# A change to a kernel

A Trainium2 kernel in raw Bass. Each change is traced through the code before it is run; then its result is given, and at the end why.

## The inputs

From the reference program:

~~~python
D_MODEL = 1024
BATCH = 1
SEQ = 512
DEPTH = 2
D_MIX = D_MODEL
D_CONV = D_MIX // 4
D_LRU = D_MIX // 4
D_ATTN = D_MIX // 2
CONV_KERNEL = 31
LRU_HEADS = 4
LRU_HEAD_DIM = D_LRU // LRU_HEADS
LRU_CONV = 4
LRU_C = 8.0
HEAD_DIM = 64
N_Q_HEADS = D_ATTN // HEAD_DIM
N_KV_HEADS = 2
GQA_REP = N_Q_HEADS // N_KV_HEADS
KV_DIM = N_KV_HEADS * HEAD_DIM
WINDOW = 128
BLOCK = 128
REL_BUCKETS = 32
REL_MAX_DIST = 128
D_FF = 2816
ALPHA = (2.0 * DEPTH) ** 0.25
BETA = (8.0 * DEPTH) ** -0.25
LN_EPS = 1e-5
D_IN = 2 * D_CONV + 2 * D_LRU + D_ATTN + 2 * KV_DIM
DEPTH_2 = 1
CTX_LEN = 256
GRID_W = 64
CHUNK = 128
ROWS_PER_CHUNK = CHUNK // GRID_W
EPS = 1e-6
SSD_HEAD_DIM = 64
SSD_HEADS = D_MODEL // SSD_HEAD_DIM
SSD_WIDTH = SSD_HEADS * SSD_HEAD_DIM
SSD_GROUPS = 4
SSD_STATE = 128
SSD_CONV = 3
DT_MIN = 0.001
DT_MAX = 0.1
GN = SSD_GROUPS * SSD_STATE
N_XBC = SSD_WIDTH + 2 * GN
N_SCAN = N_XBC + 2 * SSD_HEADS
MLP_WIDTH = D_MODEL
MLP_GROUP_DIM = 128
N_EXPERTS = 16
def setup_inputs(seed=0):
    out = dict(first_inputs(seed))
    for name, value in second_inputs(seed + 1).items():
        if name != "x":
            out[name + "_2"] = value
    return out
def setup_inputs(seed=0):
    import zlib
    import numpy as np
    out = dict(_drawn_inputs(seed))
    spreads = {}
    factors = {'lru_bx': 8.0, 'attn_sinks': 6.59, 'c_ctx_2': 2.76, 'd_skip_2': 8.0}
    for name, (base, spread) in spreads.items():
        noise = np.random.default_rng([zlib.crc32(name.encode()), seed]).standard_normal(out[name].shape)
        drawn = base * np.exp(spread * noise) if base else spread * noise
        out[name] = __import__('jax').numpy.asarray(drawn.astype(out[name].dtype))
    for name, factor in factors.items():
        out[name] = (out[name] * factor).astype(out[name].dtype)
    return out
~~~

## The kernel

This version passes the check below. Parts that the changes do not touch are left out, as marked.

~~~python
import concourse.bass as bass
from concourse import mybir
from contextlib import ExitStack
import numpy as np
def first_block_program(nc, d, mem):
    f32 = mybir.dt.float32
    ALU, ACT, AX = mybir.AluOpType, mybir.ActivationFunctionType, mybir.AxisListType
    ALPHA = (2.0 * 2) ** 0.25
    L, KT, FT, T = 2, 8, 22, 512
    HEADS, WIN = 8, 128
    SLOTS, HT, HK = 4, T // 2, FT // 2
    ctx = ExitStack()
    with ctx:
        arena, psum, scratch = mem["arena"], mem["psum"], mem["scratch"]
# ... lines 15 to 136 left out
        consts, x_tr, par_tr, par_ok, e_mm, e_ok, y_exp, y_in, lam_ok = map(sem, (
            "consts", "x_tr", "par_tr", "par_ok", "e_mm", "e_ok", "y_exp", "y_in", "lam_ok"))
# ... lines 139 to 186 left out
        def _(sp):
# ... lines 188 to 246 left out
            for l in range(L):
# ... lines 248 to 250 left out
                sp.wait_ge(consts, 1)
# ... lines 252 to 285 left out
        def _(pool):
# ... lines 287 to 302 left out
            pool.sem_inc(consts, 1)
# ... lines 304 to 358 left out
        def _(pe):
            pe.sem_inc(set_free[0], 1)
            pe.wait_ge(consts, 1)
# ... lines 362 to 367 left out
                                      x_tok[:, t, k * 128:(k + 1) * 128], ident)
                mm.then_inc(x_tr, 1)
            pe.wait_ge(rows_in, 16 * 11)
            pe.wait_ge(more_rows, 16 * (11 * (L - 1) + 9))
            for l in range(L):
                pe.transpose(psum[:, 4, l * 132:l * 132 + 70], rows[0:70, 2 * l, :], ident[0:70, 0:70])
                mm = pe.transpose(psum[:, 4, l * 132 + 70:l * 132 + 132], rows[0:62, 2 * l + 1, :],
                                  ident[0:62, 0:62])
            pe.transpose(psum[:, 4, 264:376], rows[0:112, 4, :], ident[0:112, 0:112])
            mm = pe.transpose(psum[:, 4, 376:424], rows[0:48, 5, :], ident[0:48, 0:48])
            mm.then_inc(par_tr, 1)
            pe.wait_ge(oh_in, 32)
            pe.matmul(psum[0:HEADS, 5, 0:WIN], relb[0:32, :], onehot[0:32, :], start=True, stop=True)\
              .then_inc(e_mm, 1)
            def keep_clock(b, n):
                for _ in range(n):
                    pe.matmul(bank(b), onesD, row_of.rearrange("p g c -> p (g c)"), start=True, stop=True)
            def norm_centre(n):
                pe.wait_ge(acc_ready, n + 1)
                pe.matmul(bank(NORM_AT[n]), ones768, acc, start=True, stop=True).then_inc(centre_done, 1)
            def norm_stats(n):
                at = NORM_AT[n]
                def small(b, tile, start, stop):
                    for g in range(4):
                        mm = pe.matmul(psum[32 * g:32 * g + 32, at + b, 0:128], onesD[:, 0:32],
                                       tile[:, g * 128:g * 128 + 128], start=start, stop=stop)
                    return mm
                for k in range(6):
                    if k % 2 == 0:
                        pe.wait_ge(sq_ready, n * 5 + k // 2 + 1)
                    small(2, xT[:, k, :], k == 0, False)
                keep_clock(at + 3, 2 if n % 3 == 1 else 4)
                pe.wait_ge(diff_ready, n * 4 + 4)
                pe.matmul(bank(at + 1), onesD, rT[:, 6, :], start=True, stop=False)
                pe.matmul(bank(at + 1), onesD, rT[:, 7, :], start=False, stop=True).then_inc(delta_done, 1)
                small(3, rT[:, 6, :], True, False)
                small(3, rT[:, 7, :], False, True).then_inc(delta_done, 1)
                for k in (6, 7):
                    pe.wait_ge(sq_ready, n * 5 + k - 2)
                    mm = small(2, xT[:, k, :], False, k == 7)
                mm.then_inc(var_done, 1)
                keep_clock(2 if n % 3 == 1 else 4 - at, 1)
                pe.wait_ge(rstd_small, n + 1)
                for g in range(4):
# ... lines 412 to 418 stand in the diff
                pe.wait_ge(ada_in, 16 * a + 16)
                if a == 0:
                    pe.wait_ge(silu_ok, 1)
                pe.wait_ge(set_free[(q + 1) % 2], f * 8 + 7 + (q + 1) // 2)
                for h in range(2):
                    for g in range(4):
                        mm = pe.matmul(psum[32 * g:32 * g + 32, b, 0:256], silu_c[:, 4 * h + g, :],
                                       ada_slot[:, 4 * h + g, :], start=(h == 0), stop=(h == 1))
                mm.then_inc(ada_mm, 1)
            def ada_columns():
                pe.wait_ge(ada_rows_in, 64 * 24)
                for h in range(2):
                    for g in range(4):
                        mm = pe.matmul(psum[:, set_at(3, 0) + 1, 48 * h:48 * h + 48],
                                       ada_rows[0:48, g, h * 128:h * 128 + 128], ident[0:48, 0:48],
                                       start=(g == 0), stop=(g == 3))
                mm.then_inc(ada_tr, 1)
            RAW = (B11, B21, B22)
            def products(b0, wv, sv, k, right, first, last, sums_of=None, only=None):
                left = ((0, 0, wv[:, 0, k, 0, :], B11), (0, HT, wv[:, 1, k, 0, :], B21),
                        (3, 0, sv[:, 2, k, :], B22), (1, 0, sv[:, 1, k, :], T2),
                        (1, HT, wv[:, 1, k, 1, :], T4), (2, 0, sv[:, 0, k, :], T1),
                        (2, HT, wv[:, 0, k, 1, :], T3))
                for i, (b, c, w, x) in enumerate(left):
                    if only is not None and (x in RAW) != only:
                        continue
                    if i == 3 and sums_of is not None:
                        pe.wait_ge(xs_ready, sums_of)
                    mm = pe.matmul(psum[:, b0 + b, c:c + HT], w, right(x), start=(first and c == 0),
                                   stop=last, skip_group_check=True)
                return mm
            def fine_product(b0, w, extra, x, fine, first):
                w = w.rearrange("p f (d k c) -> p f d k c", d=2, c=128)
                extra = extra.rearrange("p s (k c) -> p s k c", c=128)
                for n in range(7):
                    for k in range(2):
                        left, right = ((w[:, 0, 1, k, :], x(2 + k, 0)), (extra[:, 1, k, :], fine[:, 2, k, :]),
                                       (w[:, 1, 1, k, :], fine[:, 3, k, :]), (extra[:, 0, k, :], fine[:, 0, k, :]),
                                       (w[:, 0, 0, k, :], x(k, 0)), (w[:, 1, 0, k, :], fine[:, 1, k, :]),
                                       (extra[:, 2, k, :], x(2 + k, 1)))[n]
                        mm = pe.matmul(psum[:, b0 + n // 4, n % 4 * 128:n % 4 * 128 + 128], left, right,
                                       start=(first and k == 0 and n % 4 == 0), stop=False, skip_group_check=True)
                return mm
            def plain_product(b, w, x, first):
# ... lines 463 to 594 left out
            def mixer(l):
# ... lines 596 to 645 left out
                pe.sem_inc(gw_used, 1)
# ... lines 647 to 691 left out
        def _(act):
# ... lines 693 to 711 left out
            act.wait_ge(consts, 1)
# ... lines 713 to 724 left out
            act.wait_ge(consts, 1)
# ... lines 726 to 883 left out
        def _(dve):
# ... lines 885 to 1173 left out
            def mixer(l):
# ... lines 1175 to 1229 left out
                dve.sem_inc(diff_ready, 1)
# ... lines 1231 to 1244 left out
            dve.sem_inc(set_free[1], 1)
# ... lines 1246 to 1279 left out
def second_mixer_program(nc, d, mem):
# ... lines 1281 to 1288 left out
    with ctx:
        arena, psum = mem["arena"], mem["psum"]
# ... lines 1291 to 1335 left out
        same_head = xw[:, 0, 512:544]
        dt_part, dt_part_c = xw[:, 1, 0:T], xw[:, 1, T:T + C]
        state = [place(NT, 1024) for _ in range(2)]
        scan_at = cursor[0]
        df, db, cf, cb = (place(2, 4, CH) for _ in range(4))
        before = arena[:, scan_at:scan_at + 4096]
        c_tok = before[:, 0:2048].rearrange("p (a b) -> p a b", b=1024)
        sq_c = before[:, 2048:4096].rearrange("p (a b) -> p a b", b=C)
        xbc_c = before[:, 0:12 * C].rearrange("p (a b) -> p a b", b=C)
        sq_l = x_tok.rearrange("p a b -> p (a b)").rearrange("p (a b) -> p a b", b=T)
        v_tok = arena[:, b_tok_at:b_tok_at + NT * 1024].rearrange("p (a b) -> p a b", b=1024)
        uT = res
        sgu = state[1].rearrange("p a b -> p (a b)").rearrange("p (a b) -> p a b", b=T)
        sq_y = xbc[:, 0:8, :]
        x_flat = x_tok.rearrange("p a b -> p (a b)")
        merged = x_flat.rearrange("p (a b) -> p a b", b=T)
        tail = xbc[:, 8:16, :].rearrange("p a b -> p (a b)")
        ln_w, ln_b, bs_bc = tail[:, 0:1024], tail[:, 1024:2048], tail[:, 2048:3072]
        ws_T = tail[:, 3072:4096].rearrange("p (g i) -> p g i", g=8)
        sq_v = x_flat[:, 1024:2048]
        mixed = x_flat[:, 2048:3072].rearrange("p (s t) -> p s t", s=2)
        z_s = df.rearrange("p s h i -> p s (h i)")
        z_early = arena[:, wsum_at + 3072:wsum_at + 5120].rearrange("p (s t) -> p s t", t=T)
        def z_at(n):
            return z_early[:, n, :] if n < 4 else z_s[:, n % 2, :]
        rs_y = db.rearrange("p s h i -> p s (h i)")
        rs_y2 = cb.rearrange("p s h i -> p s (h i)")
        v_sum, v_var = place(NT), place(NT)
        ws_in = place(8, 128)
        HT = T // 2
        wsum = [arena[:, wsum_at + 1536 * i:wsum_at + 1536 * (i + 1)].rearrange("p (s k c) -> p s k c", s=3, c=128)
                for i in range(2)]
        blocks = [arena[:, scan_at + 1280 * i:scan_at + 1280 * (i + 1)].rearrange("p (b t) -> p b t", t=HT)
                  for i in range(4)]
        assert wsum_at + 3072 <= scan_at and scan_at + 5120 <= mem["size"]
        def four_sums(flat):
            return flat.rearrange("p (c k h t) -> p c k h t", c=2, k=4, h=2)
        xm_sum = four_sums(state[0].rearrange("p a b -> p (a b)"))
        y_sum = four_sums(arena[:, b_tok_at:b_tok_at + 4096])
        sgu_sum = four_sums(tail)
        merged_sum = four_sums(xbc_flat[:, 0:4096])
        T1, B11, T3, B21, B22, T2, T4 = range(7)
        PN1, PCB, PSN, PCW = 64, 80, 96, 112
        def bank(b):
# ... lines 1380 to 1386 stand in the diff
                 "ea_ready fb_ready ff_ready cc_ready pb_ready m_ready y_done y_used ln_in ws_in_s "
                 "vh_done vh_free res_out res_back v_gelu v_mean v_sq v_std v_ok ws_tr ws_ok u_ok mix_done mix_used y_sq gvar_done gstd y_ok "
                 "z_ok sums_ok xm_sums y_sums sgu_sums merged_sums first_ok collected0 collected1 sig_ok").split()
        s = {n: sem(n) for n in names}
        w_ready = [sem("w_ready0"), sem("w_ready1")]
        bank_free = [sem("bank_free0"), sem("bank_free1")]
        unit_done = s["unit_done"]
        LAT0, CTX, LAT1, UA, VP, UB, ZP, MERGE, WO = 0, 2, 8, 14, 16, 18, 20, 24, 32
        JOINT = 2 * MERGE
        KINDS = (("w_in_2", GA), ("w_in_2", GB), ("w_pa_2", 0), ("w_pb_2", 0))
        slots = ring + [arena[:, wsum_at + 3072:wsum_at + 5120]]
        assert wsum_at + 5120 <= xm_at
        joint_in = [sem("joint_in0"), sem("joint_in1"), sem("joint_in2")]
        dead = ((xm_at, xm_at + 2048), (xm_at + 24576, xm_at + 26624), (xm_at + 4096, xm_at + 6144),
                (xm_at + 20480, xm_at + 22528), (xm_at + 12288, xm_at + 14336), (xm_at + 28672, xm_at + 30720))
        mem["slots_from"] = xm_at
        mem["expert_slots"] = [arena[:, at:at + 2048].rearrange("p (r c) -> p r c", r=2) for two in dead for at in two]
        mem["expert_in"] = [nc.alloc_semaphore(f"expert_in{i}") for i in range(len(mem["expert_slots"]))]
        assert b_tok_at == xm_at + 20480 and scan_at == xm_at + 32768
        def w_blocks(u):
            return slots[(u + 2) % 3].rearrange("p (d k f c) -> p d k f c", d=2, k=4, f=2)
        block = ctx.enter_context(nc.Block())
        @block.sync
        def _(sp):
            def slot_free(pair, side):
                sp.wait_ge(unit_done, 2 * pair + side + 1)
            def tiles(w):
                return w.rearrange("(k p) c -> p k c", p=128)
            def load(side, cols, sources):
                if len(sources) == 1:
                    to = ring[side][:, 0:KT * cols].rearrange("p (k c) -> p k c", c=cols)
                    for h in range(2):
                        sp.dma_start(to[:, 4 * h:4 * h + 4, :], tiles(sources[0](512 * h, 512)))\
                          .then_inc(w_ready[side], 16)
                else:
                    to = ring[side].rearrange("p (k c) -> p k c", c=cols)
                    for h in range(2):
                        sp.dma_start(to[:, KT * h:KT * h + KT, :], tiles(sources[h](0, 1024)))\
                          .then_inc(w_ready[side], 16)
            def of(name, c0, i, step, width):
                return lambda r, n: d[name][0, r:r + n, bass.ds(i * step + c0, width)]
            def single(pair0, n, c0, name="w_in_2"):
                with sp.Fori(0, n) as i:
                    for side in range(2):
# ... lines 1431 to 1433 left out
            sp.dma_start(c_tok, d["ctx_2"][0].rearrange("(t p) n -> p t n", p=128)).then_inc(s["ctx_in"], 16)
            sp.dma_start(w_dt, tiles(d["w_in_2"][0, :, 2048:2080])).then_inc(s["wdt_in"], 16)
            sp.dma_start(d_all, d["d_skip_2"][0].partition_broadcast(128)).then_inc(s["small_in"], 16)
            sp.dma_start(dt_bias, d["dt_bias_2"][0].rearrange("a h -> (a h)").partition_broadcast(128))\
              .then_inc(s["small_in"], 16)
            sp.dma_start(a_neg, d["a_log_2"][0].rearrange("a h -> (a h)").partition_broadcast(128))\
              .then_inc(s["small_in"], 16)
            sp.dma_start(ws_in, d["w_s_2"][0].rearrange("g i j -> i g j")).then_inc(s["ws_in_s"], 16)
            single(LAT0 + 1, 1, 256)
            single(CTX, 6, 0)
            single(LAT1, 6, 512)
            sp.wait_ge(s["xml_ready"], KT)
            sp.dma_start(d["res_scratch"], res).then_inc(s["res_out"], 16)
            single(UA, 2, UC)
            for n in range(4):
                slot_free(VP + n // 2, n % 2)
                load(n % 2, 256, [of("w_in_2", VC + 256 * n, 0, 0, 256)])
            single(UB, 2, UC + 512)
            single(ZP, 3, ZC)
            sp.wait_ge(s["y_used"], 16)
            for to, name in ((ln_w, "sgu_ln_w_2"), (ln_b, "sgu_ln_b_2")):
                sp.dma_start(to, d[name][0].partition_broadcast(128)).then_inc(s["ln_in"], 16)
            sp.dma_start(bs_bc, d["b_s_2"][0].rearrange("g i -> (g i)").partition_broadcast(128))\
              .then_inc(s["ln_in"], 16)
            def joint_load(u, name, c0):
                if u:
                    sp.wait_ge(unit_done, JOINT + u)
                else:
                    sp.wait_ge(s["xbc_ready"], 12 + 16)
                    sp.wait_ge(s["z_ok"], 4)
                to = w_blocks(u).rearrange("p d k f c -> p d k (f c)")
                for half in range(2):
                    sp.dma_start(to[:, half, :, :], tiles(d[name][0, 512 * half:512 * half + 512, c0:c0 + 256]))\
                      .then_inc(joint_in[(u + 2) % 3], 16)
            joint_load(0, "w_in_2", GA)
            single(ZP + 3, 1, ZC + 768)
            for u in range(1, 16):
                name, c0 = KINDS[u % 4]
                joint_load(u, name, c0 + u // 4 * 256)
            sp.wait_ge(s["mix_used"], 8)
            sp.wait_ge(s["res_out"], 16)
            sp.dma_start(res, d["res_scratch"]).then_inc(s["res_back"], 16)
            early = mem["expert_slots"]
            for u in range(16, 20):
                joint_load(u, "w_o_2", (u - 16) * 256)
                if u < 19:
                    sp.wait_ge(unit_done, JOINT + u)
                    for n in range(4 * (u - 16), 4 * (u - 16) + 4):
                        name, j, e = ("w_gate_2", "w_up_2")[n // KT], n % KT // 2, n % 2
                        src = d[name][0, e, j * 256:(j + 1) * 256, :]
                        sp.dma_start(early[n], src.rearrange("(p r) c -> p r c", r=2)).then_inc(mem["expert_in"][n], 16)
# ... lines 1485 to 1490 stand in the diff
            for g in range(4):
                pool.memset(row_of[32 * g:32 * g + 1, g, :], 1.0)
            pool.drain()
            pool.sem_inc(s["ones_ok"], 1)
            pool.memset(pad_l, 0.0)
            pool.memset(pad_c, 0.0)
            pool.drain()
            pool.sem_inc(s["pads_ok"], 1)
            pool.memset(ones1, 1.0)
            pool.memset(ones256, 1.0 / 256)
            pool.memset(tri_f, 1.0)
            pool.memset(tri_b, 1.0)
            pool.memset(mask_f, 0.0)
            pool.memset(mask_b, 0.0)
            pool.memset(state[0], 0.0)
            pool.memset(state[1], 0.0)
            pool.drain()
            for m, fill, sign in ((tri_f, 0.0, 1), (tri_b, 0.0, -1), (mask_f, -1e30, 1), (mask_b, -1e30, -1)):
                pool.affine_select(out=m, in_=m, compare_op=ALU.is_ge, fill=fill, base=0,
                                   pattern=[[sign, 128]], channel_multiplier=-sign)
            pool.drain()
            pool.sem_inc(s["consts"], 1)
            for n in range(NT * G):
                c, g, b = n // G, n % G, n % 2
                ct = xbc[:, CM + g, c * CH:(c + 1) * CH].unsqueeze(1).to_broadcast([128, 4, CH])
                pool.wait_ge(s["ea_ready"], n + 1)
                pool.tensor_tensor(cf[:, b, :, :], cf[:, b, :, :], ct, ALU.mult)
                pool.tensor_tensor(cb[:, b, :, :], cb[:, b, :, :], ct, ALU.mult).then_inc(s["cc_ready"], 1)
                pool.wait_ge(s["fb_ready"], n + 1)
                dtb = dt[:, c, H + 4 * g:H + 4 * g + 4].unsqueeze(2).to_broadcast([128, 4, CH])
                pool.tensor_tensor(db[:, b, :, :], db[:, b, :, :], dtb, ALU.mult).then_inc(s["pb_ready"], 1)
        steps = ([(0, NT + c, 0, 0) for c in range(NC)] + [(1, NT + c, 3, 3) for c in reversed(range(NC))])
        steps_l = [(0, c, c, c + 1) for c in range(3)] + [(1, c, c, c - 1) for c in (3, 2, 1)]
        def st_banks(k):
            return (2, 3) if k % 2 == 0 else (6, 7)
        @block.tensor
        def _(pe):
            pe.sem_inc(unit_done, 2)
            pe.sem_inc(bank_free[0], 1)
            pe.sem_inc(bank_free[1], 1)
            def wait_unit(pair, side):
                pe.wait_ge(w_ready[side], pair * 32 + 32)
                pe.wait_ge(bank_free[side], pair + 1)
            def small_mean(b, tile, groups, start, stop):
# ... lines 1535 to 1543 left out
            def keep_clock(b, n):
                for _ in range(n):
                    pe.matmul(bank(b), onesD, res[:, 0, :], start=True, stop=True)
# ... lines 1547 to 1559 left out
            def units(pair0, n, x, width):
                with pe.Fori(0, n) as i:
                    for side in range(2):
                        wait_unit(i + pair0, side)
                        for k in range(KT):
                            mm = pe.matmul(psum[:, side, 0:width], ring[side][:, k * 128:(k + 1) * 128],
                                           x[:, k, :], start=(k == 0), stop=(k == KT - 1))
                        mm.then_inc(unit_done, 1)
            def cumulate(t0, n, call):
                pe.wait_ge(s["dt_ok"], call)
                for t in range(t0, t0 + n):
                    pe.matmul(psum[:, 5, t * 64:t * 64 + 16], tri_f, dta[:, t, 0:16], start=True, stop=True)
                    pe.matmul(psum[:, 5, t * 64 + 16:t * 64 + 32], tri_b, dta[:, t, 16:32], start=True, stop=True)
                    mm = pe.matmul(psum[:, 5, t * 64 + 32:t * 64 + 64], ones1, dta[:, t, :], start=True, stop=True)
                mm.then_inc(s["cum_done"], 1)
            def to_tokens(x, n, round0, x_count):
                pe.wait_ge(s["xbc_ready"], x_count)
                for r in range(3 * n):
                    if round0 + r >= 2:
                        pe.wait_ge(s["tr_used"], round0 + r - 1)
                    c, part = r // 3, r % 3
                    for q in range(4):
                        mm = pe.transpose(psum[:, 6 + r % 2, q * 128:(q + 1) * 128],
                                          x[:, 4 * part + q, c * CH:(c + 1) * CH], ident)
                    mm.then_inc(s["tr_done"], 1)
                pe.wait_ge(s["tr_used"], round0 + 3 * n)
            def unit(m, x, ready=None):
                side = m % 2
                wait_unit(m // 2, side)
                for k in range(KT):
                    if ready is not None:
                        pe.wait_ge(ready, k + 1)
                    mm = pe.matmul(bank(side), ring[side][:, k * 128:(k + 1) * 128], x[:, k, :],
                                   start=(k == 0), stop=(k == KT - 1))
                mm.then_inc(unit_done, 1)
            def states(k0, some, unit0=None):
                for k, (way, t, _, _) in enumerate(some, k0):
                    pe.wait_ge(s["xw_ready"], k + 1)
                    if k >= 2:
                        pe.wait_ge(s["st_used"], k - 1)
                    for g in range(G):
                        mm = pe.matmul(psum[:, st_banks(k)[g // 2], (g % 2) * 256:(g % 2) * 256 + 256],
                                       b_tok[:, t % NT, g * 128:(g + 1) * 128],
                                       xw[:, k % 2, g * 256:(g + 1) * 256], start=True, stop=True)
# ... lines 1604 to 1616 stand in the diff
            pe.wait_ge(s["ctx_in"], 16)
            for j, b in enumerate((2, 3, 6, 7)):
                for k in (2 * j, 2 * j + 1):
                    for t in range(NC):
                        at = (k % 2) * C + t * 128
                        mm = pe.transpose(psum[:, b, at:at + 128], c_tok[:, t, k * 128:(k + 1) * 128], ident)
                mm.then_inc(s["ctx_tr"], 1)
            unit(1, xm)
            for k in range(KT):
                pe.wait_ge(s["sqc_ready"], k + 1)
                mm = small_mean(2, sq_c[:, k, :], 2, k == 0, k == KT - 1)
            mm.then_inc(s["varc_done"], 1)
            unit(2, xm)
            pe.wait_ge(s["rootc_ok"], 1)
            spread(3, rstd_c, 2, s["spreadc"])
            unit(3, xm)
            pe.wait_ge(s["wdt_in"], 16)
            partial_dt(6, xm, T)
            pe.wait_ge(s["xmc_ready"], KT)
            partial_dt(7, xm_c, C).then_inc(s["dt_part_done"], 1)
            units(CTX, 1, xm_c, C)
            raw_dt()
            units(CTX + 1, 5, xm_c, C)
            pe.wait_ge(s["consts"], 1)
            cumulate(0, NT + NC, 1)
            units(LAT1, 2, xm, T)
            to_tokens(xbc_c, NC, 0, 4 + 12)
            units(LAT1 + 2, 2, xm, T)
            states(0, steps[:2])
            units(LAT1 + 4, 1, xm, T)
            states(2, steps[2:])
            units(LAT1 + 5, 1, xm, T)
            to_tokens(xbc, NT, 3 * NC, 12 + 16)
            states(4, steps_l, UA * 2)
            pe.wait_ge(s["st_used"], 10)
            pe.wait_ge(bank_free[0], VP + 1)
            pe.wait_ge(bank_free[1], VP + 1)
            def bcasts(n):
                c, g, b = n // G, n % G, n % 2
                if n >= 2:
                    pe.wait_ge(s["ff_ready"], n - 1)
                    pe.wait_ge(s["m_ready"], n - 1)
                    pe.wait_ge(s["y_used"], n - 1)
                chunk = slice(c * CH, (c + 1) * CH)
# ... lines 1661 to 1736 left out
            mix(0)
            mix(1)
            unit(ZP * 2 + 6, xm)
            mix(2)
            mix(3)
            unit(ZP * 2 + 7, xm)
            group_var(2)
            for g in range(4, 8):
                mix(g)
            pe.wait_ge(bank_free[0], MERGE + 1)
            pe.wait_ge(bank_free[1], MERGE + 1)
            def joint_unit(u, x, x_sum):
                m = u % 2
                wv, sv, b0 = w_blocks(u), wsum[m], 4 * m
                for k in range(4):
                    if u == 2:
                        pe.wait_ge(s["y_sums"], k + 1)
                    if u == 16:
                        pe.wait_ge(s["merged_sums"], k + 1)
                    if u == 0 and k == 2:
                        group_var(3)
                    right = {B11: x[:, k, 0:HT], B21: x[:, k + 4, 0:HT], B22: x[:, k + 4, HT:],
                             T1: x_sum[:, 0, k, 0, :], T3: x_sum[:, 0, k, 1, :],
                             T2: x_sum[:, 1, k, 0, :], T4: x_sum[:, 1, k, 1, :]}
                    for b, c, w, xb in ((0, 0, wv[:, 0, k, 0, :], B11), (0, HT, wv[:, 1, k, 0, :], B21),
                                        (3, 0, sv[:, 2, k, :], B22), (1, 0, sv[:, 1, k, :], T2),
                                        (1, HT, wv[:, 1, k, 1, :], T4), (2, 0, sv[:, 0, k, :], T1),
                                        (2, HT, wv[:, 0, k, 1, :], T3)):
                        mm = pe.matmul(psum[:, b0 + b, c:c + HT], w, right[xb], start=(k == 0 and c == 0),
                                       stop=(k == 3), skip_group_check=True)
                mm.then_inc(unit_done, 1)
            for u in range(20):
                pe.wait_ge(s["sums_ok"], u + 1)
                if u == 0:
                    pe.wait_ge(s["xm_sums"], 4)
                elif u == 1:
                    pe.wait_ge(s["mix_used"], 8)
                    pe.wait_ge(s["gstd"], 4)
                else:
                    pe.wait_ge(s["collected0" if u % 2 == 0 else "collected1"], u // 2)
                if u == 3:
                    pe.wait_ge(s["sgu_sums"], 4)
                if u >= 16:
# ... lines 1780 to 1785 stand in the diff
                for k in range(KT):
                    act.wait_ge(n_ready, k + 1)
                    act.activation(dst[:, k, :], dst[:, k, :], ACT.Identity, bias=mod[:, k, which:which + 1])\
                       .then_inc(out_ready, 1)
            def scan_units(pair0, n, pad, width, dst, tile0=0):
                act.wait_ge(s["pads_ok"], 1)
                with act.Fori(0, n) as i:
                    for side in range(2):
                        act.wait_ge(unit_done, (i + pair0) * 2 + side + 3)
                        act.copy(pad[:, side, 1:1 + width], psum[:, side, 0:width]).then_inc(bank_free[side], 1)
                    for side in range(2):
                        act.wait_ge(s["conv_done"], (i + pair0) * 2 + side + 1)
                        act.activation(dst[:, bass.ds(i * 2 + (tile0 + side), 1), :].rearrange("p a b -> p (a b)"),
                                       cv[:, side, 0:width], ACT.Silu,
                                       bias=params[:, bass.ds(i * 2 + (PCB + tile0 + side), 1)])\
                           .then_inc(s["xbc_ready"], 1)
            def softplus_exp(call, t0, n):
                act.wait_ge(s["dt_abs"], call)
                act.activation(dt_y[:, t0:t0 + n, :], dt_y[:, t0:t0 + n, :], ACT.Exp).then_inc(s["dt_exp"], 1)
            def decays(call, t0, n):
                act.wait_ge(s["ac_ready"], call)
                act.activation(w_end[:, t0:t0 + n, :], w_end[:, t0:t0 + n, :], ACT.Exp)
                act.activation(c_dec[:, t0:t0 + n, :], c_dec[:, t0:t0 + n, :], ACT.Exp).then_inc(s["w_ready2"], 1)
            def token_copies(n, round0):
                for r in range(3 * n):
                    act.wait_ge(s["tr_done"], round0 + r + 1)
                    c, part = r // 3, r % 3
                    to = x_tok[:, c, part * 512:(part + 1) * 512] if part < 2 else b_tok[:, c, :]
                    act.copy(to, bank(6 + r % 2)).then_inc(s["tr_used"], 1)
            for k in range(0, KT, 2):
                act.activation(sq_l[:, k, :], res[:, k, :], ACT.Square).then_inc(s["sql_act"], 1)
            act.wait_ge(s["varl_done"], 1)
            act.activation(rstd, psum[:, 5, 0:128], ACT.Sqrt, bias=eps6).then_inc(s["stdl_ready"], 1)
            add_shift(xm, 0, s["nl_ready"], s["xml_ready"])
            c_flat = c_in.rearrange("p a b -> p (a b)")
            for j, b in enumerate((2, 3, 6, 7)):
                act.wait_ge(s["ctx_tr"], j + 1)
                act.copy(c_flat[:, j * 512:(j + 1) * 512], bank(b))
            act.drain()
            for k in range(KT):
                act.activation(sq_c[:, k, :], c_in[:, k, :], ACT.Square).then_inc(s["sqc_ready"], 1)
            scan_units(LAT0, 1, pad_l, T, xbc)
            act.wait_ge(s["varc_done"], 1)
# ... lines 1829 to 1833 left out
            act.wait_ge(s["small_in"], 48)
            act.activation(a_neg, a_neg, ACT.Exp).then_inc(s["a_exp"], 1)
# ... lines 1836 to 1873 left out
            for n in range(NT * G):
# ... lines 1875 to 1892 left out
                if n == 8:
                    act.drain()
                    act.sem_inc(s["v_gelu"], 1)
# ... lines 1896 to 1920 left out
            for u in range(20):
                act.wait_ge(unit_done, JOINT + u + 3)
                act.copy(blocks[u % 4][:, 4, :], psum[:, 4 * (u % 2), 0:HT]).then_inc(s["first_ok"], 1)
                if u < 16 and u % 4 < 2:
                    act.wait_ge(s["collected0" if u % 2 == 0 else "collected1"], u // 2 + 1)
# ... lines 1926 to 1928 left out
        def _(dve):
# ... lines 1930 to 1944 left out
            dve.sem_inc(s["rootl_ok"], 1)
            normalise(res, xm, rstd, 0, s["spreadl"], 4, T, s["nl_ready"])
            dve.memset(rstd_c, 0.0)
            dve.wait_ge(s["ones_ok"], 1)
            dve.tensor_reduce(same_head, ident.rearrange("p (g h) -> p h g", h=32), AX.X, ALU.add)
            dve.sem_inc(s["zero_ok"], 1)
# ... lines 1951 to 2028 left out
            dve.sem_inc(s["rootc_ok"], 1)
# ... lines 2030 to 2035 left out
            dve.sem_inc(s["dt_part_ok"], 1)
            dve.wait_ge(s["a_exp"], 1)
# ... lines 2038 to 2047 left out
            dve.wait_ge(s["consts"], 1)
# ... lines 2049 to 2159 left out
            def collect(u):
# ... lines 2161 to 2170 left out
                dve.tensor_tensor(out[:, 2:4, :], out[:, 3:4, :].to_broadcast([128, 2, HT]), ps[:, 3:5, :],
                                  ALU.add).then_inc(s["collected0" if m == 0 else "collected1"], 1)
# ... lines 2173 to 2244 left out
def experts_program(nc, d, mem):
# ... lines 2246 to 2250 left out
    with ctx:
        arena, psum = mem["arena"], mem["psum"]
# ... lines 2253 to 2310 left out
        s = {n: mem["sem"]("e_" + n) for n in (
            "consts const_in ws_ready sq_act sq_dve router_in part_done part_ok shift_done var_done std_ready root_ok "
# ... lines 2313 to 2327 left out
            sp.dma_start(pair_rows, d["pair_selector"]).then_inc(s["const_in"], 16)
            def load(n):
                q, u = n // UNITS, n % UNITS
                name, j, e = ("w_gate_2", "w_up_2", "w_down_2")[u // KT], u % KT // 2, u % 2
                src = d[name][0, 2 * q + e, j * 256:(j + 1) * 256, :]
                sp.dma_start(ring[n % SLOTS], src.rearrange("(p r) c -> p r c", r=2)).then_inc(w_ready[n % SLOTS], 16)
            sp.wait_ge(s["var_done"], 1)
            load(12)
            load(13)
            sp.wait_ge(s["tok_ok"], 2 * NT)
            load(16)
            load(17)
            for t in range(NT):
                sp.wait_ge(s["xf_ok"], t + 1)
                sp.dma_start(xf_dram[t * 128:(t + 1) * 128, :], xf_tok[:, t, :]).then_inc(s["xf_out"], 16)
            sp.wait_ge(s["xf_out"], 16 * NT)
            load(14)
            load(15)
            for n in range(SLOTS, UNITS * PAIRS):
                sp.wait_ge(s["unit_used"], used(n - SLOTS))
                load(n)
            last = UNITS * PAIRS - SLOTS + (2 - UNITS * PAIRS) % SLOTS
            sp.wait_ge(s["unit_used"], used(last))
            sp.dma_start(final_w, d["final_norm_w_2"].partition_broadcast(128)).then_inc(s["final_in"], 16)
            for t in range(NT):
                sp.wait_ge(s["out_ok"], t + 1)
                sp.dma_start(d["out"][0, t * 128:(t + 1) * 128, :], out_tok[:, t, :]).then_inc(s["out_done"], 16)
            sp.wait_ge(s["out_done"], 16 * NT)
        @block.gpsimd
        def _(pool):
            pool.memset(onesD, 1.0 / 1024)
            pool.memset(w_scaled, 0.0)
            pool.memset(ones_row, 1.0)
            pool.memset(eps6, 1e-6)
            pool.drain()
            pool.sem_inc(s["consts"], 1)
            pool.wait_ge(s["xf_out"], 16 * NT)
            for q in range(PAIRS):
                pool.wait_ge(s["token_ok"], q + 1)
                if q:
                    pool.wait_ge(s["xg_tr"], 2 * q)
                pool.indirect_dma_start(xg_tok, None, xf_dram,
                                        bass.IndirectOffsetOnAxis(ap=index[:, 0:1], axis=0))\
                    .then_inc(s["gather_in"], 16)
# ... lines 2372 to 2378 stand in the diff
                        pe.wait_ge(s["tok_ok"], r - 1)
                    for k in range(4):
                        out = psum[:, 6 + r % 2, k * 128:(k + 1) * 128]
                        if r < 2 * NT:
                            mm = pe.transpose(out, res[:, 4 * (r % 2) + k, (r // 2) * 128:(r // 2 + 1) * 128], ident)
                        else:
                            col = mod[:, 40 + 4 * (r % 2) + k, 0:1]
# ... lines 2386 to 2391 stand in the diff
                    mm = pe.matmul(psum[32 * g:32 * g + 32, 5, 0:128], onesD[:, 0:32],
                                   squares[:, k, g * 128:g * 128 + 128], start=(k == 0), stop=(k == KT - 1))
            mm.then_inc(s["var_done"], 1)
            pe.wait_ge(s["ws_ready"], 1)
            for j in range(2):
                for g in range(4):
                    mm = pe.matmul(psum[32 * g:32 * g + 32, 2, :], w_scaled[:, 4 * j + g, :], res[:, 4 * j + g, :],
                                   start=(j == 0), stop=(j == 1))
            mm.then_inc(s["part_done"], 1)
            for k in range(KT):
                mm = pe.matmul(psum[:, 3, 0:E], mod[:, 24 + k, 0:1].to_broadcast([128, 128]), w_router[:, k, :],
                               start=(k == 0), stop=(k == KT - 1))
            mm.then_inc(s["shift_done"], 1)
            pe.wait_ge(s["root_ok"], 1)
            pe.transpose(psum[:, 1, 0:128], root, ident).then_inc(s["root_tr"], 1)
            pe.wait_ge(s["part_ok"], 1)
            for t in range(NT):
                mm = pe.matmul(psum[:, 4, t * E:(t + 1) * E], logit_part[:, t * 128:(t + 1) * 128],
                               same_expert[:, 0:E], start=True, stop=True)
            mm.then_inc(s["logit_done"], 1)
            to_rows(range(2, 4))
            pe.wait_ge(s["aff_ok"], 1)
            for t in range(NT):
                mm = pe.transpose(psum[0:E, 0, t * 128:(t + 1) * 128], aff[:, t, :], ident)
            mm.then_inc(s["affT_done"], 1)
            to_rows(range(4, 2 * NT + 2))
            for r in range(2):
                for h in range(2):
                    for w, x in enumerate((nscale, mod[:, 24:32, 0])):
                        mm = pe.matmul(psum[64 * h:64 * h + 64, 5, 8 * w + r:8 * w + 8:2], ident[:, r::2], x[:, h::2],
                                       start=True, stop=True, skip_group_check=True)
            mm.then_inc(s["perm_done"], 1)
            def keep_clock(n):
# ... lines 2425 to 2431 stand in the diff
                pe.matmul(psum[:, 1, :], pair_rows[:, q, :], aff_rows, start=True, stop=True)\
                  .then_inc(s["gates_done"], 1)
            def gathered(q):
                pe.wait_ge(s["gather_in"], 16 * q + 16)
                for k in range(KT):
                    mm = pe.transpose(psum[:, 2 + k // 4, (k % 4) * 128:(k % 4 + 1) * 128],
                                      interleaved(xg_tok, k), ident)
                    if k % 4 == 3:
                        mm.then_inc(s["xg_tr"], 1)
            def both_experts(bank0, x, n, j):
                for e in range(2):
                    pe.wait_ge(w_ready[(n + e) % SLOTS], landed(n + e))
                for r in range(2):
                    k = 2 * j + r
                    for half in range(2):
                        for e in range(2):
                            mm = pe.matmul(psum[64 * e:64 * e + 64, bank0 + half, :], x[:, k, 64 * e:64 * e + 64],
                                           ring[(n + e) % SLOTS][:, r, half * 512:(half + 1) * 512],
                                           start=(k == 0), stop=(k == KT - 1))
                mm.then_inc(s["unit_used"], 2)
            def put_back(q, m, bank):
                if m < 2:
                    pe.wait_ge(s["y_free"], 2 * q + m + 1)
                t, half = m // 2, m % 2
                pe.matmul(psum[:, bank, :], scatters[:, q % 3, t * 128:(t + 1) * 128],
                          y[:, half * 512:(half + 1) * 512], start=True, stop=True)\
                  .then_inc(s["sc_done"], 1)
            def put_back_after(q, m):
                if m >= 2:
                    pe.wait_ge(s["res_ok"], 8 * q + m - 1)
                elif q:
                    pe.wait_ge(s["res_ok"], 8 * q)
                put_back(q, m, 4 + m % 2)
            def pair(q):
                pe.wait_ge(s["xg_act"], q + 1)
                pe.wait_ge(s["xg_dve"], q + 1)
                for u in range(0, 2 * KT, 2):
                    both_experts(2 * (u // KT), xg, UNITS * q + u, u % KT // 2)
                    if q and u in (2, 4, 6, 8):
                        put_back_after(q - 1, (u - 2) // 2)
                    if u == 10 and q + 1 < PAIRS:
                        pe.wait_ge(s["silu_ok"], q + 1)
                        rows_of(q + 1)
# ... lines 2475 to 2500 left out
            keep_clock(6)
# ... lines 2502 to 2509 left out
        def _(act):
            for k in range(0, KT, 2):
                act.activation(squares[:, k, :], res[:, k, :], ACT.Square).then_inc(s["sq_act"], 1)
            act.wait_ge(s["consts"], 1)
# ... lines 2514 to 2562 left out
        def _(dve):
# ... lines 2564 to 2571 left out
            dve.wait_ge(s["consts"], 1)
# ... lines 2573 to 2579 left out
            dve.sem_inc(s["root_ok"], 1)
# ... lines 2581 to 2583 left out
            dve.sem_inc(s["rstd_ok"], 1)
# ... lines 2585 to 2616 left out
            dve.wait_ge(s["consts"], 1)
# ... lines 2618 to 2714 left out
        mem = {"arena": ctx.enter_context(nc.sbuf_tensor("arena", [128, size], f32)),
               "psum": ctx.enter_context(nc.psum_tensor("psum", [128, 8, 512], f32)),
               "scratch": scratch, "size": size}
# ... lines 2718 to 2740 left out
~~~

## The check

Each version is built for the chip and then run in the instruction-level simulator with its race detector on. The run must end, and the outputs must be finite and agree with the reference within bounds. A version can fail by a data race, a semaphore race, a deadlock, NaN or inf, wrong values, a read of memory that it has not written, or a refusal by the build. The simulator fills memory that was never written with NaN and refuses most reads of bytes that still belong to an earlier tile.

## Change 1, to the kernel above

~~~diff
--- before.py
+++ after.py
@@ -412,7 +412,7 @@
                     mm = pe.matmul(psum[:, at + 3, g * 128:g * 128 + 128], row_of[:, g, :], rstd,
                                    start=True, stop=True)
                 mm.then_inc(rstd_done, 1)
-                keep_clock(2 if n % 3 == 1 else 4 - at, (1, 3, 3)[n % 3])
+                keep_clock(2 if n % 3 == 1 else 4 - at, 9 if n == 5 else (1, 3, 3)[n % 3])
             def ada_chunk(f, j):
                 a, q = 6 * f + j, j // 2
                 b = set_at(f, (q + 1) % 2) + j % 2
@@ -1380,7 +1380,7 @@
             return psum[:, b, :]
         def par(c):
             return params[:, c:c + 1]
-        names = ("ctx_in small_in wdt_in ones_ok pads_ok consts ctx_tr ctx_t a_exp "
+        names = ("ctx_in small_in wdt_in mean_ok ones_ok pads_ok consts ctx_tr ctx_t a_exp "
                  "unit_done sqc_ready varc_done zero_ok stdc_ready nc_ready xmc_ready sql_act sql_dve varl_done "
                  "stdl_ready rootl_ok spreadl rootc_ok spreadc nl_ready xml_ready dt_part_done dt_part_ok dt_mm dt_abs dt_exp dt_ok cum_done ac_ready w_ready2 tr_done "
                  "tr_used xw_ready st_done st_used  conv_done xbc_ready bc_done tm_ready "
@@ -1485,6 +1485,8 @@
         @block.gpsimd
         def _(pool):
             pool.memset(onesD, 1.0 / 1024)
+            pool.drain()
+            pool.sem_inc(s["mean_ok"], 1)
             pool.memset(eps6, 1e-6)
             pool.memset(row_of, 0.0)
             pool.drain()
@@ -1604,13 +1606,13 @@
                     mm.then_inc(s["st_done"], 1)
                     if unit0 is not None and k - k0 < 4:
                         unit(unit0 + k - k0, xm)
-            pe.wait_ge(s["ones_ok"], 1)
-            keep_clock(3, 2)
+            pe.wait_ge(s["mean_ok"], 1)
             for k in range(KT):
                 pe.wait_ge(s["sql_dve" if k % 2 else "sql_act"], k // 2 + 1)
                 mm = small_mean(5, sq_l[:, k, :], 4, k == 0, k == KT - 1)
             mm.then_inc(s["varl_done"], 1)
             keep_clock(3, 1)
+            pe.wait_ge(s["ones_ok"], 1)
             pe.wait_ge(s["rootl_ok"], 1)
             spread(4, rstd, 4, s["spreadl"])
             unit(0, xm, s["xml_ready"])
@@ -1780,6 +1782,8 @@
                     joint_unit(u, merged, merged_sum)
                 else:
                     joint_unit(u, *((xm, xm_sum), (xm, xm_sum), (y, y_sum), (sgu, sgu_sum))[u % 4])
+            pe.wait_ge(s["collected0"], 10)
+            keep_clock(0, 5)
         @block.scalar
         def _(act):
             def add_shift(dst, which, n_ready, out_ready):
@@ -2372,7 +2376,6 @@
         @block.tensor
         def _(pe):
             pe.sem_inc(s["unit_used"], SLOTS)
-            pe.wait_ge(s["consts"], 1)
             def to_rows(rounds):
                 for r in rounds:
                     if r >= 2:
@@ -2386,6 +2389,7 @@
                             mm = pe.matmul(out, col.to_broadcast([128, 128]), ident, start=True, stop=True)
                     mm.then_inc(s["tok_tr"], 1)
             to_rows(range(2))
+            pe.wait_ge(s["consts"], 1)
             for k in range(KT):
                 pe.wait_ge(s["sq_dve" if k % 2 else "sq_act"], k // 2 + 1)
                 for g in range(4):
@@ -2425,7 +2429,7 @@
                 for _ in range(n):
                     pe.matmul(psum[:, 3, :], onesD, ident.unsqueeze(1).to_broadcast([128, 4, 128]), start=True,
                               stop=True)
-            keep_clock(9)
+            keep_clock(12)
             def rows_of(q):
                 pe.matmul(psum[:, 0, :], pair_rows[:, q, :], slot_rows, start=True, stop=True)\
                   .then_inc(s["rows_done"], 1)
~~~

### Trace

1. Hunks in order.
   - First block: the second `keep_clock` of norm n = 5 runs 9 matmuls instead of 3 into bank `4 - at`.
   - Second program, names: adds `mean_ok`.
   - Pool: a drain and `mean_ok` increment now sit between `memset(onesD)` and `memset(eps6)`.
   - PE start: the `ones_ok` wait becomes `mean_ok`, `keep_clock(3, 2)` goes, and `ones_ok` is awaited only before `spread(4, ...)`.
   - PE end: waits `collected0` >= 10, then 5 matmuls to bank 0 from `onesD` and `res[:, 0, :]`.
   - Experts: the `consts` wait moves after `to_rows(range(2))`; `keep_clock(9)` becomes 12.

2. Norm n = 5. `(1, 3, 3)[2]` was 3 and is now 9. The bank, operands and position after `rstd_done` are unchanged. There is no new semaphore, and the six extra writes follow three of the same kind on PE. A reader of that bank would need an order against the first three as well. Nothing printed conflicts, though the value `NORM_AT[5]` is left out.

3. `mean_ok` counts: one increment and one wait at 1. `pool.drain()` stands before the increment, so `onesD` has landed. The PSUM page of the Trainium skill (PSUM — Partial Sum Buffer) says an increment on a plain sequencer instruction is no completion signal while drain waits for an idle engine, so this signal covers `onesD` and nothing later.

4. What did the old `ones_ok` wait cover? Pool order was `memset(onesD)`, `memset(eps6)`, `memset(row_of)`, drain, four `row_of` ones, drain, `ones_ok`. Three tensors hung on it.
   - `onesD` is read by the mean matmuls and `keep_clock(3, 1)`; `mean_ok` closes it.
   - `row_of` would be read by `spread`; `pe.wait_ge(s["ones_ok"], 1)` now stands before that call. The body of `spread` is left out, but everything it could need from Pool's opening is covered.
   - `eps6` needs its reader followed on ScalarE.

5. ScalarE start, with the helper definitions passed over: `for k in range(0, KT, 2)` issues four Square activations (k = 0, 2, 4, 6) from `res` to `sq_l`, each incrementing `sql_act`. Then come `act.wait_ge(s["varl_done"], 1)` and `act.activation(rstd, psum[:, 5, 0:128], ACT.Sqrt, bias=eps6)`. ScalarE has no wait of its own on `ones_ok` here; `scan_units` with `pads_ok` is called later. Its only order with `memset(eps6)` must come through `varl_done`.

6. Where does `varl_done` get its history? PE waits `mean_ok` >= 1, then for k = 0 `sql_act` >= 1, k = 1 `sql_dve` >= 1, k = 4 `sql_act` >= 3, and k = 7 `sql_dve` >= 4; the last matmul increments `varl_done`. In the old code `ones_ok` preceded that loop, so `memset(eps6)` → drain → `ones_ok` → PE → `varl_done` → Sqrt was a chain. Now the PE `ones_ok` wait comes after the increment of `varl_done`. `mean_ok` is raised before `memset(eps6)` is even issued, so it carries no order for it.

7. Can the DVE side restore the chain? Its opening lines are left out. The printed lines show `dve.wait_ge(s["ones_ok"], 1)` after `normalise(res, xm, ...)` and `dve.memset(rstd_c, 0.0)`, which suggests that no earlier DVE wait on it exists. The `sql_dve` squares come before that normalise. `small_mean`'s body is also left out; nothing printed shows a semaphore there. On the printed lines, the Pool write of `eps6` and the ScalarE bias read are unordered.

8. Does timing change the kind of failure? Pool has one short drain and a tiny memset, while ScalarE runs four 512-column squares and then PE runs 32 matmuls. The write will almost surely land first in simulated time, so NaN from unwritten bytes is unlikely. The missing order is what the race detector sees.

9. End of PE: even units u = 0, 2, ..., 18 give ten `collected0` increments, so >= 10 is reachable. Unit 19 uses b0 = 4, so bank 0 last held u = 18. The same kind of wait guards bank reuse at u = 2 to 18: before u = 18, `collected0` >= 9. `keep_clock` reads `res[:, 0, :]`; the residual writes by DVE are in left-out lines, and tile 0 belongs to u = 16, two units before the awaited collect. No fault is shown.

10. Experts: `to_rows(range(2))` handles r = 0 and 1, with no `tok_ok` wait, and reads `res` and `ident` into banks 6 and 7. None of these is a Pool constant of this block. `onesD` is first read after the moved `consts` wait. `std_ready` and later work still follow `var_done`, which still follows `consts`, so its `eps6` keeps its chain. The three extra matmuls to bank 3 precede the same successors as the nine.

11. Weighing: the certain item on the printed order is `eps6` in the second program, written by Pool after `mean_ok` and read by ScalarE after `varl_done`, with no path between them. It is met early in that block, before the end-of-block matmuls. The forecast is a data race on `eps6`. The remaining chance of passing lies in a left-out DVE or `small_mean` wait.

Verdict before the run: it fails with a data race (chance of passing: 8 in 100).

### Result

The version failed with a data race.

~~~text
RaceCondition: Single-core race (core 0)
READ(arena) without proper synchronization with prior op WRITE(arena) which is Pool instruction #81, but this READ is only synchronized with Pool instructions through #80.
Prior Instruction I-12203 :  PL Memset out=[dt.float32@arena_set+9474:[[53000, 128], [1, 1]]] mode=Const constant=897988541 
Current Instruction I-14258 : ACT Activation wait:S[m_varl_done]>=1 out=[dt.float32@arena_set+11563:[[53000, 128], [1, 128]]] in=[dt.float32@psum_set+2560:[[4096, 128], [1, 128]], dt.float32@arena_set+9474:[[53000, 128], [1, 1]], 1, 0] func=ActivationFunctionType.Sqrt  update:S[m_stdl_ready]++1
~~~

## Trying a fix

Step 6 found it. Pool instruction #81 is `memset(eps6)`, the first after the `mean_ok` increment; the Sqrt's bias reads it at `arena` offset 9474. Its wait `varl_done` >= 1 reaches Pool only through #80. The memset must precede the drain behind `mean_ok`.

~~~diff
--- before.py
+++ after.py
@@ -1486,7 +1486,7 @@
         def _(pool):
             pool.memset(onesD, 1.0 / 1024)
+            pool.memset(eps6, 1e-6)
             pool.drain()
             pool.sem_inc(s["mean_ok"], 1)
-            pool.memset(eps6, 1e-6)
             pool.memset(row_of, 0.0)
             pool.drain()
~~~

The drain now covers `onesD` and `eps6`, so `mean_ok`, PE and `varl_done` order the write before the Sqrt. `row_of` stays behind `ones_ok`, which PE awaits before `spread`. No count, space or wait changes, so no new deadlock arises. The remaining risk is a hidden second fault: the closing `keep_clock(0, 5)` against left-out readers of bank 0 or writers of `res`, or the moved `consts` wait. That risk looks small. Chance of passing: 88 in 100.

The patched version passed the check.

The run confirms that the patched lines order the bias write before the Sqrt, in the simulator only (not run on a chip). The patch cures the fault. `mean_ok` now also waits for the `eps6` memset; PE still starts the mean matmuls without waiting for `row_of`. "The memset must precede the drain" is too strong: `act.wait_ge(s["ones_ok"], 1)` before the Sqrt would also order it.

## Why change 1 failed

A read on one engine of what another wrote needs a semaphore path from an increment that follows the write; the Trainium skill (Trainium Architecture — The Big Picture) says that engines synchronize only through semaphores. In the passing kernel PE waited `ones_ok` before the mean matmuls, and two drains lie between the `eps6` memset and that increment, so PE's own increment passed the order on to ScalarE.

On a chip the order is missing too: the skill pages call unsynchronised access between engines a real hazard, and a late memset would give Sqrt a stale bias. The memset is tiny and the reader comes after squares and matmuls, so a wrong result is unlikely in practice (not run).

The trace in hindsight. The forecast of a data race on `eps6` was right. Steps 5 and 6 decided it and hold. Step 1 miscounts: the changed `keep_clock` is the third in `norm_stats`, not the second, though it is the second into bank `4 - at` for n = 5; nothing in the forecast rests on this. Step 7 leaned on the left-out DVE opening and `small_mean` body; the message settles that neither supplied the order. Steps 2, 9 and 10 cleared the other hunks, partly on left-out lines. The patched version keeps those hunks and passed, so the simulator found no fault in them together; none was tested alone. The timing in step 8 is an estimate that no run measured.

To carry over. When an early wait is replaced by a narrower signal, list every tensor the old semaphore covered and follow each to its readers, including readers on a third engine that were ordered only through the waiting engine's own increments.
